# A change to a kernel

A Trainium2 kernel in raw Bass. Each change is traced through the code before it is run; then its result is given, and at the end why.

## The inputs

From the reference program:

~~~python
D_MODEL = 1024
BATCH = 1
SEQ = 256
DEPTH = 1
MEM_LEN = 256
MLA_NOPE = 128
MLA_ROPE = 64
MLA_V = 128
MLA_HEADS = D_MODEL // MLA_V
MLA_KV_RANK = 256
GLA_HEADS = 4
GLA_DK = D_MODEL // 2 // GLA_HEADS
GLA_DV = D_MODEL // GLA_HEADS
GLA_GATE_RANK = 16
GLA_GATE_NORMALIZER = 16.0
GLA_CHUNK = 64
MEM_HEADS = 4
MEM_DQK = 64
MEM_DV = D_MODEL // MEM_HEADS
N_BRANCHES = 3
D_FF = 4 * D_MODEL
ATTN_BLOCK = 128
ROPE_THETA = 10000.0
EPS = 1e-6
IN_SPLITS = (
    MLA_HEADS * (MLA_NOPE + MLA_ROPE),
    MLA_KV_RANK,
    MLA_ROPE,
    GLA_HEADS * GLA_DK,
    GLA_HEADS * GLA_DK,
    GLA_HEADS * GLA_DV,
    GLA_GATE_RANK,
    GLA_HEADS * GLA_DV,
    MEM_HEADS * MEM_DQK,
    N_BRANCHES * D_MODEL,
)
D_IN = sum(IN_SPLITS)
GRID_W = 64
CTX_LEN = 256
HEAD_DIM = 64
A_HEADS = 8
A_KV_HEADS = 2
A_GROUPS = A_HEADS // A_KV_HEADS
B_HEADS = 8
B_KV_HEADS = 2
B_GROUPS = B_HEADS // B_KV_HEADS
WINDOW = 128
BLOCK = 128
D_FF_2 = 2816
CONV_WIDTH = 3
LN_EPS = 1e-5
N_MOD = 6
def setup_inputs(seed=0):
    out = dict(first_inputs(seed))
    for name, value in second_inputs(seed + 1).items():
        if name != "x":
            out[name + "_2"] = value
    return out
def setup_inputs(seed=0):
    import zlib
    import numpy as np
    out = dict(_drawn_inputs(seed))
    spreads = {}
    factors = {'g_mix': 4.041,
     'b_gate': 8.0,
     'g_ckv': 8.0,
     'g_q_nope': 8.0,
     'g_k_nope': 8.0,
     'g_q_rope': 8.0,
     'g_k_rope': 8.0,
     'b_gla_gate': 8.0,
     'g_gla_out': 8.0,
     'g_mem': 8.0,
     'g_q_mem': 8.0,
     'g_k_mem': 8.0,
     'g_ffn': 3.334,
     'ctx_2': 8.0,
     'c_ctx_2': 6.141,
     'b_mod_2': 5.738,
     'b_in_2': 8.0,
     'attn_sink_2': 8.0,
     'q_norm_g_2': 8.0,
     'k_norm_g_2': 8.0,
     'w_branch_b_2': 2.958,
     'ln1_b_2': 2.876,
     'conv_b_2': 8.0,
     'ln2_b_2': 2.85}
    for name, (base, spread) in spreads.items():
        noise = np.random.default_rng([zlib.crc32(name.encode()), seed]).standard_normal(out[name].shape)
        drawn = base * np.exp(spread * noise) if base else spread * noise
        out[name] = jnp.asarray(drawn.astype(out[name].dtype))
    for name, factor in factors.items():
        out[name] = (out[name] * factor).astype(out[name].dtype)
    return out
~~~

## The kernel

This version passes the check below. Parts that the changes do not touch are left out, as marked.

~~~python
from contextlib import ExitStack
import numpy as np
import concourse.bass as bass
import concourse.mybir as mybir
F32 = mybir.dt.float32
F32R = mybir.dt.float32r
I32 = mybir.dt.int32
I8 = mybir.dt.int8
ALU = mybir.AluOpType
ACT = mybir.ActivationFunctionType
AX = mybir.AxisListType
P = 128
D = 1024
SEQ = 256
# ... lines 15 to 27 left out
HEADS, KVH, HD = 8, 2, 64
GROUP = HEADS // KVH
FF2 = 2816
FT2 = FF2 // P
GRID_W = 64
# ... lines 33 to 67 left out
class Plan:
    def __init__(self):
        self.no, self.unit, self.landed, self.cols = {}, {}, [], []
        loads = [0] * RING
        for i, (name, kts, per_unit) in enumerate(panels()):
            self.no[name], self.unit[name] = i, len(self.landed)
            for u in range(len(self.landed), len(self.landed) + kts // UNIT):
                loads[u % RING] += 16 * per_unit
                self.landed.append(loads[u % RING])
                self.cols.append(NARROW.get(name, COLS))
# ... lines 78 to 80 left out
PLAN = Plan()
def uses(names, banks=2):
    return {n: (i % banks, i // banks) for i, n in enumerate(names)}
GATE_COLS = {"gate1": (16, ("mod.4", "mod.5")), "gate2": (40, ("mod.10", "mod.11"))}
AB_KEYS, AB_QUERIES = 5, 6
# ... lines 86 to 94 left out
MLA_PAIRS, AB_PAIRS = H_MLA // 2, HEADS * T
# ... lines 96 to 104 left out
def t_names():
# ... lines 106 to 114 left out
    out += g("x2", 4) + g("qA", 2) + g("kA", 2)
    out += pairs_t("AB", AB_PAIRS, {AB_GATE: g("gate1", 2), AB_KEYS: g("kB", 2), AB_QUERIES: g("qB", 2)})
# ... lines 117 to 119 left out
def attention_t(name, n, extra={}):
    out = []
    for i in range(n + 1):
        if i < n:
            out.append(f"{name}.PT{i}")
        if i >= 1:
            out.append(f"{name}.O{i - 1}")
# ... lines 127 to 133 left out
T_USE = uses(t_names())
S_USE = uses([f"MEM.{i}" for i in range(H_MEM)] + ["gla.0.0", "gla.0.1", "gla.off"]
             + [f"gla.{s}.{t}" for s in range(1, 8) for t in range(T)]
             + [f"MLA.{i}" for i in range(H_MLA)] + [f"AB.{i}" for i in range(2 * HEADS * T)])
LT_ORDER = ["me", "h", "y", "hc", "h2", "x2", "oab", "ym", "x3"]
class Room:
# ... lines 140 to 142 left out
        self.at = at
# ... lines 144 to 146 left out
    def here(self):
        return Room(self.at)
    def stationary(self):
        return Room(-(-(self.at - self.FIRST) // self.TILE) * self.TILE + self.FIRST)
def hybrid_kernel(nc, a, out):
    ctx = ExitStack()
    with ctx:
        def sem(name):
            return ctx.enter_context(nc.semaphore(name))
        def sb(name, shape, dt=F32, room=None):
            room = base if room is None else room
            v = nc.alloc_sbuf_tensor_at(name, shape, dt, offset=room.at)
            room.take(int(np.prod(shape[1:])) * (1 if dt is I8 else 4))
            return v
        base = Room(16512)
        acc = [ctx.enter_context(nc.psum_tensor(f"acc{i}", [P, T, COLS], F32)) for i in range(2)]
        tb = [ctx.enter_context(nc.psum_tensor(f"turned{i}", [P, COLS], F32)) for i in range(2)]
# ... lines 164 to 168 left out
        lta = [sb(f"lta_{n}", [P, KT, SEQ], F32R) for n in ("hi", "lo")]
# ... lines 170 to 172 left out
        vcol = sb("vcol", [P, 96])
        ccol = sb("ccol", [P, 4, 2 * FT2])
        modc = sb("modc", [P, 48])
        modx = sb("modx", [P, 16])
        ln1c = sb("ln1c", [P, 16])
        x3c = sb("x3c", [P, 16])
        strip_cols = sb("strip_cols", [P, 3])
        one_col, strips = strip_cols[:, 0:1], strip_cols[:, 1:3]
# ... lines 181 to 186 stand in the diff
        prob = sb("prob", [P, 2, COLS])
        probT = sb("probT", [P, 2, COLS])
        work = sb("work", [P, T, D])
        stat = sb("stat", [P, 8, 16])
        soft = sb("soft", [P, 4, 10])
        gains = sb("gains", [P, 6 * 64 + DV_GLA + HEADS])
        ROWS, at = {}, 0
        for name, n in (("g_mem", 8), ("g_mix", 8), ("g_ffn", 8), ("g_ckv", 2), ("c_2", 8), ("c_ctx_2", 8),
# ... lines 195 to 200 left out
        GAIN, at = {}, 0
        for name, n in (("g_q_rope", 64), ("g_k_rope", 64), ("g_q_mem", 64), ("g_k_mem", 64), ("q_norm_g_2", 64),
                        ("k_norm_g_2", 64), ("g_gla_out", DV_GLA), ("attn_sink_2", HEADS)):
            GAIN[name] = gains[:, at:at + n]
            at += n
        shared = base.stationary()
        one = shared.here()
        arena = sb("arena", [P, 20736], F32, one)
        ckT = [sb(f"ckT_{n}", [P, 2, SEQ], F32R, one) for n in ("hi", "lo")]
# ... lines 210 to 219 left out
        gqT, gkT = ar(4096, H_GLA, SEQ), ar(5120, H_GLA, SEQ)
        mqT, mkT = ar(4096, 2, SEQ), ar(4608, 2, SEQ)
        decay = ar(6144, H_GLA, SEQ)
# ... lines 223 to 231 left out
        zb, ze = ar(11264, H_GLA, SEQ), ar(12288, H_GLA, SEQ)
        zflag = ar(13312, H_GLA * T, P)
        wg, aT = ar(14336, 512), ar(14848, SEQ)
# ... lines 235 to 238 left out
        gqd, gkd = ar(18592, H_GLA, SEQ), ar(19616, H_GLA, SEQ)
        qnT, knT = ar(15360, H_MLA, SEQ), ar(17408, H_MLA, SEQ)
        qrT, kpT = ar(19456, H_MLA // 2, SEQ), ar(20480, SEQ)
# ... lines 242 to 248 left out
        ltb = [sb(f"ltb_{n}", [P, KT, SEQ], F32R, shared) for n in ("hi", "lo")]
        last = shared.here()
        kvx = sb("kvx", [P, T, COLS], F32, shared)
        two = shared.stationary()
        msum = [work[:].rearrange("p t (j c) -> p (t j) c", c=COLS), turn]
        ff = [sb(f"ff_{n}", [P, D_FF // P, SEQ], F32R, two) for n in ("hi", "lo")]
        up = [prob, probT]
        later = shared.stationary()
# ... lines 257 to 264 stand in the diff
        inverse_row = sb("inverse_row", [P, P], F32, three)
        ym = work
        four = later.here()
        lnrow = sb("lnrow", [P, 2, D], F32, four)
        actT = [sb(f"act_{n}", [P, FT2, SEQ], F32R, four) for n in ("hi", "lo")]
        upv = [prob, probT]
        conv = [sb("conv", [P, 4, SEQ], F32, four)[:], work[:, 0].rearrange("p (j s) -> p j s", j=4)]
        sig = sb("sig", [P, 2, SEQ], F32, last)
        tap = sb("tap", [P, 4, 4], F32, last)
# ... lines 274 to 276 left out
        t_full = [sem(f"turned_full{i}") for i in range(2)]
        t_free = [sem(f"turned_free{i}") for i in range(2)]
# ... lines 279 to 293 left out
        def ev(name):
            if name not in once:
                once[name] = sem(name)
            return once[name]
        def rope(eng, done, y1, y2, x1, x2, cos, sin, tmp):
            done(eng.tensor_tensor(y1, x1, cos, ALU.mult))
            done(eng.tensor_tensor(tmp, x2, sin, ALU.mult))
            done(eng.tensor_tensor(y1, y1, tmp, ALU.subtract))
# ... lines 302 to 304 left out
        def heads(v, n):
            return v.rearrange("p (h c) -> p h c", h=n)
# ... lines 307 to 313 left out
        def keys(eng, done, br):
            k0, x0 = 768 * br + 512, 256 * br
            for t in range(T):
                turned_keys = heads(work[:, t, 512:640], KVH)
                rope_2d(eng, done, turned_keys, heads(qkv[:, t, k0:k0 + 128], KVH), KVH, t, work[:, t, 640:1024])
                for j, src in enumerate((turned_keys, heads(kvx[:, t, x0:x0 + 128], KVH))):
                    done(eng.tensor_copy(kdup[:, j, t, :].rearrange("p (h e c) -> p h e c", e=2, c=HD),
                                         src.unsqueeze(2).broadcast_to([P, KVH, 2, HD])))
            eng.sem_inc(ev(("kA_normed", "kB_normed")[br]), 1)
        def queries(eng, done, br, t):
            src = heads(qkv[:, t, 768 * br:768 * br + 512], HEADS)
            rope_2d(eng, done, heads(work[:, t, 0:512], HEADS), src, HEADS, t, work[:, t, 640:1024])
        def normed(t):
# ... lines 327 to 335 stand in the diff
        def lt_done(name, g=3):
            return 4 * LT_ORDER.index(name) + g + 1
        block = ctx.enter_context(nc.Block())
        def rows(w, k):
            return w[k * UNIT * P:(k + 1) * UNIT * P, :].rearrange("(k p) n -> p k n", p=P)
        def loads_of(name, k):
            w, w2 = a["w_in"], a["w_in_2"]
            kind, c = name.rstrip("0123456789"), int("".join(ch for ch in name if ch.isdigit()) or 0)
# ... lines 344 to 367 left out
        def _(sp):
            for t in range(T):
                sp.dma_start(memx[:, t], a["mem"][t * P:(t + 1) * P, :]).then_inc(ev(f"mem{t}_landed"), 16)
            def bias_load(name):
                n = n_gate[name]
                sp.wait_ge(bias_used, n + 1)
                if name == "CX":
                    for j, first in enumerate((512, 1280)):
# ... lines 376 to 382 left out
            def panel(name):
                for k in range(units_of(name)):
# ... lines 385 to 388 left out
                    if name == "DN1" and k == RING:
                        sp.wait_ge(ev("x3_residual"), 1)
                        for i, v in enumerate(("ln2_g_2", "ln2_b_2")):
# ... lines 392 to 401 left out
            for name in PLAN.no:
# ... lines 403 to 411 left out
                elif name.startswith("UP"):
# ... lines 413 to 428 left out
                if name == "MK1":
                    for k, src in enumerate((a["conv_w_2"][0], a["conv_w_2"][1], a["conv_w_2"][2], a["conv_b_2"])):
                        sp.dma_start(vrow[1 + k // 2][44 * (k % 2):44 * (k % 2) + 44, :],
                                     src.rearrange("(r c) -> r c", c=P)).then_inc(ev("conv_rows_landed"), 16)
                    for k, vec in enumerate(("ln1_g_2", "ln1_b_2")):
# ... lines 434 to 437 left out
                if name == "G00":
                    b, k = T_USE["qr.1"]
                    sp.wait_ge(t_full[b], k + 1)
                    sp.dma_start(ar(8192, T, D), a["ctx_2"].rearrange("(t p) d -> p t d", p=P))\
                      .then_inc(ev("ctx_landed"), 16)
                if name == "OUT1":
                    b, k = T_USE["ym.3"]
                    sp.wait_ge(t_full[b], k + 1)
                    for i, v in enumerate(("ln1_g_2", "ln1_b_2")):
                        sp.dma_start(lnrow[:, i], a[v].partition_broadcast(P)).then_inc(ev("ln1_landed"), 16)
            for t in range(T):
                for g in range(2):
                    part = slice(COLS * g, COLS * g + COLS)
# ... lines 451 to 454 left out
        def _(pool):
            order = Order(pool, pool_order)
            order.done(pool.memset(ident[:], 0.0))
            pool.affine_select(out=ident[:], in_=ident[:], compare_op=ALU.not_equal, fill=1.0, base=0,
# ... lines 459 to 463 left out
            pool.affine_select(out=keep_past[:], in_=keep_past[:], compare_op=ALU.is_ge, fill=NEG, base=0,
                               pattern=[[-1, P]], channel_multiplier=1)
            pool.affine_select(out=keep_next[:], in_=keep_next[:], compare_op=ALU.is_ge, fill=NEG, base=0,
# ... lines 467 to 475 left out
            for half in range(P // GRID_W):
                lane = slice(GRID_W * half, GRID_W * half + GRID_W)
                for t in range(T):
                    order.done(pool.memset(stat[lane, 7, t:t + 1], float(P // GRID_W * t + half)))
                order.done(pool.iota(stat[lane, 7, 2:3].bitcast(I32), pattern=[[0, 1]], base=0, channel_multiplier=1))
            pool.sem_inc(ev("grid_ready"), 1)
            for n, s in enumerate((64, 32, 16, 8, 4, 2, 1)):
                odd = gmask[:, n, :].rearrange("p (m e w) -> p m e w", e=2, w=s)[:, :, 1, :]
                order.done(pool.memset(odd, 1))
                order.done(pool.affine_select(out=odd, in_=odd, compare_op=ALU.is_ge, fill=0.0, base=0,
# ... lines 486 to 539 left out
            pool.wait_ge(t_full[b], k + 1)
# ... lines 541 to 545 left out
            def conv_product(c, i=None):
# ... lines 547 to 552 left out
                hi, lo = (v[:, 2 * c:2 * c + 2, :] if i is None else v[:, bass.ds(4 * i + 2 * c, 2), :] for v in actT)
                pool.tensor_tensor(lo, cv[:, 2:4], hi.bitcast(F32), ALU.subtract).then_inc(conv_mul, 1)
# ... lines 555 to 563 left out
        def _(pe):
            pe.sem_inc(unit_used, RING)
            def unit(name, k, lhs, n=COLS, first_kt=None, i=None, per=0, tokens=range(T), announce=False):
# ... lines 567 to 569 left out
                last = k == units_of(name) - 1
# ... lines 571 to 596 left out
            def t_begin(name):
                b, k = T_USE[name]
                pe.wait_ge(t_free[b], k + 1)
# ... lines 600 to 615 left out
            def attend(name, n, scores, blocks, values, fill_a=None, fill_b=None, after=None):
# ... lines 617 to 620 left out
                for i in range(n + 1):
# ... lines 622 to 635 left out
                    if i >= 1:
                        b, k = T_USE[f"{name}.PT{i - 1}"]
                        pe.wait_ge(t_free[b], k + 2)
# ... lines 639 to 642 left out
            def attend_pairs(name, n, scores, blocks, values, fill_units, after=None, fill_rest=None):
                def score(p):
                    banks = [s_begin(f"{name}.{2 * p + e}") for e in range(2)]
# ... lines 646 to 651 left out
                for p in range(n):
# ... lines 653 to 663 left out
                    for e in range(2):
                        b, k = T_USE[f"{name}.PT{2 * p + e}"]
                        pe.wait_ge(t_free[b], k + 2)
# ... lines 667 to 685 left out
            def mod_turn(c):
                b, k = T_USE[f"mod.{c}"]
                pe.wait_ge(t_free[b], k + 2)
# ... lines 689 to 727 left out
            pe.wait_ge(t_free[b], k + 2)
# ... lines 729 to 743 left out
            for name in ("mqT", "mkT"):
                b, k = T_USE[name]
                pe.wait_ge(t_free[b], k + 2)
            def mem_scores(h, bank):
                lane = slice(64 * (h % 2), 64 * (h % 2) + 64)
# ... lines 749 to 766 left out
            for g in ("gqT.0", "gqT.1", "gkT.0", "gkT.1"):
                b, k = T_USE[g]
                pe.wait_ge(t_free[b], k + 2)
# ... lines 770 to 841 left out
            for g in ("kn.2", "kn.3"):
                b, k = T_USE[g]
                pe.wait_ge(t_free[b], k + 2)
            def mla_scores(p, banks):
                last = [None, None]
                for t in range(T):
                    for e in range(2):
                        pe.matmul(banks[e][:, P * t:P * t + P * (t + 1)], qnT[:, 2 * p + e, P * t:P * t + P],
                                  knT[:, 2 * p + e, 0:P * (t + 1)], start=True, stop=False)
                    for e in range(2):
                        lane = slice(64 * e, 64 * e + 64)
                        last[e] = pe.matmul(banks[e][:, P * t:P * t + P * (t + 1)], qrT[lane, p, P * t:P * t + P],
                                            kpT[lane, 0:P * (t + 1)], start=False, stop=True)
                return last
# ... lines 856 to 886 left out
            def up_turn(c, i=None):
                pe.wait_ge(up_done, c + 1 + (2 * i if i is not None else 0))
                for g in range(2):
                    b, k = T_USE[f"WU{c}.{g}"]
                    pe.wait_ge(t_free[b], k + 1 + (2 * i if i is not None else 0))
                    for kk in range(2):
                        for t in range(T):
                            ins = pe.transpose(tb[b][:, 256 * kk + P * t:256 * kk + P * t + P],
                                               up[c % 2][:, t, P * (2 * g + kk):P * (2 * g + kk) + P], ident[:])
                    ins.then_inc(t_full[b], 1)
# ... lines 897 to 916 left out
            for c in range(2):
                for k in range(D_FF // P // UNIT):
# ... lines 919 to 930 left out
                    if c == 0 and k % 2 == 0:
                        for g in range(2):
                            b, n = T_USE[f"WU{k // 2}.{g}"]
                            pe.wait_ge(t_free[b], n + 2)
# ... lines 935 to 943 left out
            def turn_keys(br, groups=range(KVH)):
                name = ("kA", "kB")[br]
# ... lines 946 to 953 left out
            def turn_queries(br, groups=range(2)):
                name = ("qA", "qB")[br]
# ... lines 956 to 964 left out
            def turned(*names):
                for g in names:
                    b, k = T_USE[g]
                    pe.wait_ge(t_free[b], k + 2)
            for k in range(4):
                if k == 1:
                    turn_queries(0)
                elif k == 3:
                    turn_keys(0)
                unit("IN2", k, lta)
            turned("kA.0", "kA.1", "qA.0", "qA.1")
            def ab_pair(p):
                return p // (HEADS // 2 * T), p % (HEADS // 2 * T) // T, p % T
            def ab_scores(p, banks):
# ... lines 979 to 987 stand in the diff
                for kt in range(4):
                    v = qkv[:, kt, 768 * br + 640:768 * br + 768] if kt < 2 else \
                        kvx[:, kt - 2, 256 * br + 128:256 * br + 256]
                    for e in range(2):
                        pe.matmul(bank[HD * e:HD * e + HD, 0:P], v[:, group:group + HD],
                                  probT[:, e, P * kt:P * kt + P], start=(kt == 0), stop=(kt == 3))
                pe.wait_ge(ev("ab_sums"), p + 1)
                for e in range(2):
                    ins = pe.matmul(bank[HD * e:HD * e + HD, P:2 * P],
                                       soft[:, (2 * p + e) % 4, 8:9].broadcast_to([P, HD]), ident[:],
# ... lines 998 to 1018 left out
            def ab_turn(i, g):
                if i == AB_GATE:
                    gate_rows("gate1", (g,))
                elif i == AB_KEYS:
                    turn_keys(1, (g,))
                elif i == AB_QUERIES:
# ... lines 1025 to 1066 left out
            def conv_turn(c, i=None):
                s, k = PLAN.bank(f"UP{c}")
                pe.wait_ge(panel_out[s], k + 2 + (i if i is not None else 0))
                for g in range(2):
                    b, k = T_USE[f"UP{c}.{g}"]
                    pe.wait_ge(t_free[b], k + 1 + (2 * i if i is not None else 0))
                    for kk in range(2):
                        for t in range(T):
                            ins = pe.transpose(tb[b][:, 256 * kk + P * t:256 * kk + P * t + P],
                                               upv[c % 2][:, t, P * (2 * g + kk):P * (2 * g + kk) + P], ident[:])
                    ins.then_inc(t_full[b], 1)
# ... lines 1078 to 1094 left out
        def _(act):
            order = Order(act, act_order)
            def split(u, i=None, per=0, landings=0):
# ... lines 1098 to 1102 left out
                act.copy(whi[:, s, :, 0:n], raw[:, s, :, 0:n]).then_inc(hi_ready, 1)
            cursor = [0]
            def ahead(pos):
                while cursor[0] < min(pos + AHEAD, PLAN.units):
                    split(cursor[0])
                    cursor[0] += 1
            def panel_wait(name, du=0):
                act.wait_ge(unit_used, RING + last_unit(name) + 1 + du)
            def evac(name, dst, n=COLS, func=ACT.Copy):
                ahead(last_unit(name) + 1)
                panel_wait(name)
                s, _ = PLAN.bank(name)
                act.activation(dst, acc[s][:, :, 0:n], func).then_inc(panel_out[s], 1)
            def lt_act(name, lt, groups=range(4), before=None):
                for g in groups:
# ... lines 1118 to 1120 left out
                    act.wait_ge(t_free[b], k + 2)
                    act.copy(lt[0][:, 2 * g:2 * g + 2, :].rearrange("p a b -> p (a b)"), turn[:, g % 2])\
# ... lines 1123 to 1126 left out
            def t_out(name, dst, n=COLS, scale=1.0, parts=None):
                b, k = T_USE[name]
                act.wait_ge(t_full[b], k + 1)
                act.activation(dst, tb[b][0:(parts or P), 0:n], ACT.Copy, scale=scale).then_inc(t_free[b], 1)
            def attend(name, n, exps, at_scores, at_turn, blocks, after=None):
                def exp(i):
                    ahead(at_scores(i))
                    g = STEPS[name][0] + i
                    b, _ = S_USE[f"{name}.{i}"]
# ... lines 1136 to 1138 left out
                for i in range(n):
                    ahead(at_turn(i))
                    if i >= 2:
                        b, k = T_USE[f"{name}.O{i - 2}"]
                        act.wait_ge(t_full[b], k + 1)
# ... lines 1144 to 1148 left out
            def attend_pairs(name, n, exps, first, units, blocks, between=None, after=None):
                def exp(p):
                    for e in range(2):
                        i = 2 * p + e
                        g = STEPS[name][0] + i
                        b, _ = S_USE[f"{name}.{i}"]
# ... lines 1155 to 1158 left out
                for p in range(n):
                    ahead(first + units(p))
                    if p >= 1:
                        b, k = T_USE[f"{name}.O{p - 1}"]
                        act.wait_ge(t_full[b], k + 1)
# ... lines 1164 to 1185 left out
            def normed_memory(name, dst, n):
# ... lines 1187 to 1189 left out
                s, _ = PLAN.bank(name)
# ... lines 1191 to 1220 left out
            act.copy(ckT[0][:].rearrange("p a b -> p (a b)"), turn[:, 0]).then_inc(ev("ckT_hi"), 1)
# ... lines 1222 to 1227 left out
            def mem_after(i):
                if i == 0:
                    evac("V1", gv[:, :, COLS:2 * COLS])
                elif i < 3:
# ... lines 1232 to 1250 left out
            act.wait_ge(t_full[b], k + 1)
            ahead(last_unit("Q0") + 1)
            for name, dst, f in (("gqT", gqT, DK_GLA ** -0.5), ("gkT", gkT, 1.0)):
                for g in range(2):
                    t_out(f"{name}.{g}", dst[:, 2 * g:2 * g + 2, :].rearrange("p a b -> p (a b)"), scale=f)
            u0 = PLAN.unit["Q1"]
            for s in range(1, 9):
# ... lines 1258 to 1267 left out
                elif s in (6, 8):
# ... lines 1269 to 1283 left out
            for t in range(T):
                for g in range(2):
                    t_out(f"go.{2 * t + g}", og[:, t, 2 * g:2 * g + 2, :].rearrange("p a b -> p (a b)"))
# ... lines 1287 to 1290 left out
            act.wait_ge(t_free[b], k + 2)
# ... lines 1292 to 1303 left out
            for g in range(4):
                ahead(PLAN.unit["G11"] + g)
                t_out(f"qn.{g}", qnT[:, 2 * g:2 * g + 2, :].rearrange("p a b -> p (a b)"), scale=col("g_q_nope"))
            for g in range(2):
                t_out(f"qr.{g}", qrT[:, 2 * g:2 * g + 2, :].rearrange("p a b -> p (a b)"))
            t_out("kp", kpT, 256)
            for g in range(4):
                t_out(f"kn.{g}", knT[:, 2 * g:2 * g + 2, :].rearrange("p a b -> p (a b)"), scale=col("g_k_nope"))
            def mla_exps(i, slot, row, bank):
                for t, (first, n) in enumerate(((0, P), (P, 2 * P))):
# ... lines 1314 to 1337 left out
            def up_hi_of(c, i=None):
                d = 2 * i if i is not None else 0
                for g in range(2):
                    b, k = T_USE[f"WU{c}.{g}"]
                    act.wait_ge(t_full[b], k + 1 + d)
                    ft = 4 * c + 2 * g
                    dst = ff[0][:, ft:ft + 2, :] if i is None else ff[0][:, bass.ds(8 * i + ft, 2), :]
                    act.copy(dst.rearrange("p a b -> p (a b)"), tb[b][:]).then_inc(up_hi, 1)
            def up_relu(c, i=None):
                s, _ = PLAN.bank(f"WU{c}")
# ... lines 1348 to 1371 left out
                name, c = f"IN{3 + n}", COLS * n
                s, k = PLAN.bank(name)
                ahead(last_unit(name) + 1)
                act.wait_ge(panel_out[s], k + 2)
                act.activation(gate2[:, :, c:c + COLS], gate2[:, :, c:c + COLS], ACT.Sigmoid).then_inc(gate_sig, 1)
            def gate_row_out(name):
                for g in range(2):
# ... lines 1379 to 1392 stand in the diff
                    act.activation(soft[:, row, 6:7], GAIN["attn_sink_2"][:, h:h + 1], ACT.Exp,
                                   bias=soft[:, row, 2:3], scale=-1.0)
                return act.activation(prob[:, slot, :], bank[:], ACT.Exp, bias=soft[:, row, 2:3],
                                      scale=HD ** -0.5, accum_out=soft[:, row, 4:5])
            def ab_between(i):
                if i == 1:
                    sqrt("ab", stat[:, 2:4, :])
            def ab_after(i):
                if i == AB_KEYS:
                    keys_out(1)
                elif i == AB_QUERIES:
                    queries_out(1)
                elif i == AB_GATE:
# ... lines 1406 to 1410 left out
            def oab_hi(g):
                b, k = T_USE[f"AB.O{AB_SPAN * (g + 1) - 1}"]
                act.wait_ge(t_free[b], k + 2)
                act.copy(ltb[0][:, 2 * g:2 * g + 2, :], oabT[:, 2 * g:2 * g + 2, :]).then_inc(lt_hi, 1)
# ... lines 1415 to 1423 left out
            def x3_turned(t, g):
                n = 2 * t + g
                b, k = T_USE[f"x3.{n}"]
                if n < 3:
                    act.wait_ge(t_full[b], k + 1)
                    if n >= 2:
                        act.wait_ge(lt_ready, lt_done("x3", n - 2))
                    for j in range(4):
                        c, part = 4 * g + j, slice(P * j, P * j + P)
                        ins = act.activation(turn[:, n % 2, part], tb[b][:, part], ACT.Identity,
                                             bias=x3c[:, 8 + c:9 + c], scale=x3c[:, c:c + 1])
                    ins.then_inc(t_free[b], 1)
                act.wait_ge(t_free[b], k + 2)
                act.copy(ltb[0][:, 4 * g:4 * g + 4, P * t:P * t + P], turn[:, n % 2].rearrange("p (j s) -> p j s", j=4))\
# ... lines 1438 to 1451 left out
            def conv_of(c, i=None):
# ... lines 1453 to 1455 left out
                for j in range(4):
                    b, k = T_USE[f"UP{c}.{j // 2}"]
                    act.wait_ge(t_full[b], k + 1 + 2 * d)
                    act.activation(cv[:, j], tb[b][:, 256 * (j % 2):256 * (j % 2) + 256], ACT.Identity,
                                   bias=tap[:, 3, j:j + 1], scale=tap[:, 1, j:j + 1]).then_inc(conv_lin, 1)
                b, k = T_USE[f"UP{c}.0"]
                act.wait_ge(t_free[b], k + 2 + 2 * d)
                act.activation(sig[:], cv[:, 0:2], ACT.Sigmoid).then_inc(conv_sig, 1)
            def conv_hi(c, i=None):
# ... lines 1465 to 1467 left out
                act.copy(dst, conv[c % 2][:, 2:4]).then_inc(ev("conv_hi"), 1)
            def upv_out(c, i=None):
                s, _ = PLAN.bank(f"UP{c}")
                panel_wait(f"UP{c}", 8 * i if i is not None else 0)
                act.copy(upv[c % 2][:], acc[s][:]).then_inc(panel_out[s], 1)
# ... lines 1473 to 1489 left out
        def _(dve):
            order = Order(dve, dve_order)
            done = order.done
            for s in panel_out + t_free + s_free:
# ... lines 1494 to 1497 left out
            def split(u, i=None, per=0):
# ... lines 1499 to 1501 left out
                dve.tensor_tensor(wlo[:, s, :, 0:n], raw[:, s, :, 0:n], whi[:, s, :, 0:n].bitcast(F32), ALU.subtract)\
                   .then_inc(split_ready, 1)
            cursor = [0]
            def ahead(pos):
                while cursor[0] < min(pos + AHEAD, PLAN.units):
                    split(cursor[0])
                    cursor[0] += 1
# ... lines 1509 to 1526 left out
            def lt_dve(name, lt, scale=None, shift=None, groups=range(4), between=None):
                def low(g):
                    dve.wait_ge(lt_hi, lt_done(name, g))
                    dve.tensor_tensor(lt[1][:, 2 * g:2 * g + 2, :].rearrange("p a b -> p (a b)"), turn[:, g % 2],
                                      lt[0][:, 2 * g:2 * g + 2, :].bitcast(F32).rearrange("p a b -> p (a b)"),
                                      ALU.subtract).then_inc(lt_ready, 1)
                for g in groups:
# ... lines 1534 to 1536 left out
                    dve.wait_ge(t_full[b], k + 1)
                    if scale is None:
                        ins = dve.tensor_copy(turn[:, g % 2], tb[b][:])
                    else:
                        for kk in range(2):
                            half, c = slice(256 * kk, 256 * kk + 256), 2 * g + kk
# ... lines 1543 to 1548 left out
                    ins.then_inc(t_free[b], 1)
# ... lines 1550 to 1564 left out
            def mod_row(c):
                b, k = T_USE[f"mod.{c}"]
                dve.wait_ge(t_full[b], k + 1)
                dve.tensor_copy(modrow[:], tb[b][0:STRIP_ROWS, :]).then_inc(t_free[b], 1)
# ... lines 1569 to 1581 left out
            def mod_sums(c, pos):
                n = c - MOD_CTX
                if n >= MOD_LOOP + 2:
                    b, k = T_USE[f"mod.{c - 2}"]
                    dve.wait_ge(t_full[b], k + 1)
# ... lines 1587 to 1590 left out
            def mod_out(c):
                b, k = T_USE[f"mod.{c}" if c >= MOD_CTX else f"modt.{c}"]
                dve.wait_ge(t_full[b], k + 1)
# ... lines 1594 to 1596 left out
                dve.tensor_tensor(modc[:, 4 * c:4 * c + 4], m[:, :, 0], col("b_mod_2", 4 * c, 4), ALU.add)\
                    .then_inc(t_free[b], 1)
                dve.wait_ge(t_free[b], k + 2)
            def attend(name, n, maxima, sums, weigh, at_scores, at_turn, after=None):
# ... lines 1601 to 1607 left out
                for i in range(n + 1):
# ... lines 1609 to 1615 left out
                    if i >= 1:
                        b, k = T_USE[f"{name}.O{i - 1}"]
                        dve.wait_ge(t_full[b], k + 1)
                        weigh(i - 1, soft[:, (STEPS[name][0] + i - 1) % 4, 8:10], tb[b]).then_inc(t_free[b], 1)
                    if after:
                        after(i)
            def attend_pairs(name, n, maxima, sums, weigh, first, units, after=None, early_sums=False):
# ... lines 1623 to 1637 left out
                for p in range(n):
# ... lines 1639 to 1646 left out
                    dve.wait_ge(t_full[b], k + 1)
                    weigh(p, rows_of(p), tb[b]).then_inc(t_free[b], 1)
                    if after:
                        after(p)
            def vectors(g):
                b, k = T_USE[f"vec.{g}"]
                dve.wait_ge(t_full[b], k + 1)
# ... lines 1654 to 1661 left out
                dve.sem_inc(t_free[b], 1)
# ... lines 1663 to 1722 left out
            dve.wait_ge(t_full[b], k + 1)
# ... lines 1724 to 1737 left out
            for g in range(2):
                b, k = T_USE[f"z.{g}"]
                dve.wait_ge(t_full[b], k + 1)
# ... lines 1741 to 1743 left out
                ins.then_inc(t_free[b], 1)
                dve.wait_ge(t_free[b], k + 2)
# ... lines 1746 to 1768 left out
            dve.wait_ge(t_full[b], k + 1)
# ... lines 1770 to 1772 left out
            ins.then_inc(t_free[b], 1)
            dve.wait_ge(t_free[b], k + 2)
# ... lines 1775 to 1870 left out
            for g in ("gqT.0", "gqT.1", "gkT.0", "gkT.1"):
                b, k = T_USE[g]
                dve.wait_ge(t_free[b], k + 2)
            for s in range(1, 9):
# ... lines 1875 to 1886 left out
                elif s >= 3:
# ... lines 1888 to 1926 left out
            def mla_after(p):
# ... lines 1928 to 1930 left out
                elif p == 2:
# ... lines 1932 to 1934 left out
            def mix(c):
                part = slice(COLS * c, COLS * c + COLS)
                b, k = T_USE[f"MLA.O{MLA_PAIRS // 2 * (c + 1) - 1}"]
                dve.wait_ge(t_free[b], k + 2)
# ... lines 1939 to 1951 left out
            for c in range(2):
                name, part = f"WO{c}", slice(COLS * c, COLS * c + COLS)
# ... lines 1954 to 1975 left out
            def up_lo(c, i=None):
                for g in range(2):
                    b, _ = T_USE[f"WU{c}.{g}"]
                    ft = 4 * c + 2 * g
                    dve.wait_ge(up_hi, 2 * c + g + 1 + (4 * i if i is not None else 0))
                    hi, lo = (v[:, ft:ft + 2, :] if i is None else v[:, bass.ds(8 * i + ft, 2), :] for v in ff)
                    dve.tensor_tensor(lo.rearrange("p a b -> p (a b)"), tb[b][:],
                                      hi.bitcast(F32).rearrange("p a b -> p (a b)"), ALU.subtract)\
                        .then_inc(t_free[b], 1)
# ... lines 1985 to 2005 left out
            for c in range(2):
# ... lines 2007 to 2013 left out
                        ahead(PLAN.unit["WD0"] + MOD_TURN[n - 1])
                        mod_out(MOD_CTX + MOD_LOOP + n - 1)
                if c == 1:
                    ahead(PLAN.unit["IN0"] - 1)
                    mod_out(6 * D // COLS - 1)
                    lt_dve("x2", lta, modc[:, 8:16], modc[:, 0:8], (0, 1))
                name, part = f"WD{c}", slice(COLS * c, COLS * c + COLS)
                p = panel_wait(name)
# ... lines 2022 to 2028 stand in the diff
                        ahead(PLAN.unit["IN1"] + t)
                        queries(dve, done, 0, t)
                    dve.sem_inc(ev("qA_normed"), 1)
                elif c == 1:
                    keys(dve, done, 0)
            def norm_sums(t):
                for v, s, _, square in normed(t):
# ... lines 2036 to 2038 left out
            def ab_step(i):
                return i // (HEADS * T), 2 * (i % (HEADS * T) // (2 * T)) + i % 2, i // 2 % T
            def ab_maxima(i, s, bank):
                br, h, t = ab_step(i)
                if br == 0:
# ... lines 2044 to 2046 left out
                if br == 0:
                    return dve.tensor_scalar(s[:, 2:3], s[:, 0:1], -HD ** -0.5, GAIN["attn_sink_2"][:, h:h + 1],
                                             ALU.mult, ALU.min)
                return neg(s, 1, HD ** -0.5)
# ... lines 2051 to 2055 left out
            def ab_weigh(p, rows, bank):
                br, h, t = ab_step(2 * p)
                done(dve.tensor_copy(inverse_row[:], bank[:, P:2 * P]))
                return dve.tensor_tensor(oabT[:, 4 * br + h // 2, P * t:P * t + P], bank[:, 0:P], inverse_row[:], ALU.mult)
            def oab_lo(g):
                dve.wait_ge(lt_hi, lt_done("oab", g))
                dve.tensor_tensor(ltb[1][:, 2 * g:2 * g + 2, :], oabT[:, 2 * g:2 * g + 2, :],
                                  ltb[0][:, 2 * g:2 * g + 2, :].bitcast(F32), ALU.subtract).then_inc(lt_ready, 1)
            def ab_after(i):
                if i == 0:
                    for t in range(T):
                        dve.wait_ge(ev("ab_sq"), t + 1)
                        norm_sums(t)
                    var(stat[:, 2:4, :], HD).then_inc(ev("ab_var"), 1)
                elif i == 1:
                    inverse("ab", stat[:, 2:4, :])
                    dve.sem_inc(ev("ab_inverse"), 1)
                elif i == 2:
# ... lines 2074 to 2079 stand in the diff
                    oab_lo(i // AB_SPAN - 1)
                if i in IN_DONE:
                    c = IN_DONE.index(i)
                    biased(f"IN{3 + c}", gate2[:, :, COLS * c:COLS * c + COLS])
            def merge(br, c):
                name, part = f"B{'AB'[br]}{c}", slice(COLS * c, COLS * c + COLS)
                p = panel_wait(name)
                dve.wait_ge(gate_sig, 6 + 2 * br + 2)
                g = gate2[:, :, D * br + COLS * c:D * br + COLS * c + COLS]
                if br == 0:
                    frees(name, dve.tensor_tensor(ym[:, :, part], p[:], g, ALU.mult))
                else:
                    for e in range(2):
                        half = slice(256 * e, 256 * e + 256)
# ... lines 2094 to 2106 left out
            def residual(src, g, t):
                part = slice(COLS * g, COLS * g + COLS)
# ... lines 2109 to 2128 left out
            def first_half(gate, src):
                panel_wait(f"{src}0")
                for g in range(2):
                    b, k = T_USE[f"{gate}.{g}"]
                    dve.wait_ge(t_free[b], k + 2)
# ... lines 2134 to 2138 left out
            def normalized(t):
                spread_of("ln1", t)
                v = inverse_spread("ln1", t)
                for half in (slice(0, COLS), slice(COLS, D)):
                    dve.tensor_scalar(x[:, t, half], x[:, t, half], mean_of(t), v, ALU.subtract, ALU.mult)\
                       .then_inc(ev("x3_ready"), 1)
            def x3_low(t, g):
                n = 2 * t + g
                dve.wait_ge(lt_hi, lt_done("x3", n))
                part = slice(P * t, P * t + P)
                dve.tensor_tensor(ltb[1][:, 4 * g:4 * g + 4, part], turn[:, n % 2].rearrange("p (j s) -> p j s", j=4),
                                  ltb[0][:, 4 * g:4 * g + 4, part].bitcast(F32), ALU.subtract).then_inc(lt_ready, 1)
# ... lines 2151 to 2167 left out
            dve.wait_ge(t_full[b], k + 1)
            for j in range(4):
                c, part = 4 + j, slice(P * j, P * j + P)
                ins = dve.tensor_scalar(turn[:, 1, part], tb[b][:, part], x3c[:, c:c + 1], x3c[:, 8 + c:9 + c],
                                        ALU.mult, ALU.add)
            ins.then_inc(t_free[b], 1)
# ... lines 2174 to 2179 left out
            def conv_taps(c, i=None):
                d, cv = i if i is not None else 0, conv[c % 2]
                for pair in range(2):
                    b, _ = T_USE[f"UP{c}.{pair}"]
                    dve.wait_ge(conv_lin, 4 * c + 2 * pair + 2 + 8 * d)
                    for v, to, of in ((0, slice(1, SEQ), slice(0, SEQ - 1)), (2, slice(0, SEQ - 1), slice(1, SEQ))):
                        for e in range(2):
                            j = 2 * pair + e
                            ins = dve.scalar_tensor_tensor(cv[:, j, to], tb[b][:, 256 * e:256 * e + 256][:, of],
                                                           tap[:, v, j:j + 1], cv[:, j, to], ALU.mult, ALU.add)
                        done(ins)
                    dve.sem_inc(t_free[b], 1)
# ... lines 2192 to 2209 left out
            for t in range(T):
                for g in range(2):
                    part = slice(COLS * g, COLS * g + COLS)
                    for i, op in enumerate((ALU.mult, ALU.add)):
# ... lines 2214 to 2217 left out
            for t in range(T):
# ... lines 2219 to 2226 left out
                halves_of = (slice(0, COLS), slice(COLS, D))
# ... lines 2228 to 2255 left out
~~~

## The check

Each version is built for the chip and then run in the instruction-level simulator with its race detector on. The run must end, and the outputs must be finite and agree with the reference within bounds. A version can fail by a data race, a semaphore race, a deadlock, NaN or inf, wrong values, a read of memory that it has not written, or a refusal by the build. The simulator fills memory that was never written with NaN and refuses most reads of bytes that still belong to an earlier tile.

## Change 1, to the kernel above

~~~diff
--- before.py
+++ after.py
@@ -181,6 +181,7 @@
         sic = sb("sic", [P, 16])
         rot = sb("rot", [P, 2, T, 64])
         bias = sb("bias", [P, 2, COLS])
+        past_wm = base.here()
         wm = sb("wm", [P, KT // UNIT, UNIT, COLS])
         modrow = sb("modrow", [STRIP_ROWS, COLS])
         turn = sb("turn", [P, 2, COLS])
@@ -257,8 +258,11 @@
         gate_row = sb("gate_row", [P, D], F32, later)
         three = later.here()
         qkv = sb("qkv", [P, T, 1536], F32, three)
-        qT = [sb(f"qT_{b}", [P, HEADS // 2, SEQ], F32, three) for b in "ab"]
-        kT = [sb(f"kT_{b}", [P, KVH, 2 * SEQ], F32, three) for b in "ab"]
+        qT = [[sb(f"qT_{b}_{n}", [P, HEADS // 2, SEQ], F32R, r) for n in ("hi", "lo")]
+              for b, r in (("a", three), ("b", past_wm))]
+        kT = [[sb(f"kT_{b}_{n}", [P, KVH, 2 * SEQ], F32R, r) for n in ("hi", "lo")]
+              for b, r in (("a", three), ("b", past_wm))]
+        norm_room = sb("norm_room", [P, 4, 128], F32, three)
         kdup = sb("kdup", [P, 2, T, KVH * 2 * HD], F32, three)
         gate2 = sb("gate2", [P, T, 2 * D], F32, three)
         oabT = sb("oabT", [P, KT, SEQ], F32, three)
@@ -327,9 +331,9 @@
             room = oabT[:, 4 * t + 2:4 * t + 4, :].rearrange("p a b -> p (a b)")
             return ((heads(qkv[:, t, 768:1280], HEADS), stat[:, 2, 8 * t:8 * t + 8], "q_norm_g_2", heads(room, HEADS)),
                     (heads(qkv[:, t, 1280:1408], KVH), stat[:, 3, 2 * t:2 * t + 2], "k_norm_g_2",
-                     heads(qT[1][:, t, 0:128], KVH)),
+                     heads(norm_room[:, t], KVH)),
                     (heads(kvx[:, t, 256:384], KVH), stat[:, 3, 4 + 2 * t:6 + 2 * t], "k_norm_g_2",
-                     heads(qT[1][:, 2 + t, 0:128], KVH)))
+                     heads(norm_room[:, 2 + t], KVH)))
         BIASED = ["G20", "G21", "G10", "G11", "G00", "G01", "CX"] + [f"IN{c}" for c in range(7)]
         STEPS = {"MEM": (0, H_MEM), "MLA": (H_MEM, H_MLA), "AB": (H_MEM + H_MLA, 2 * HEADS * T)}
         n_gate = {n: i for i, n in enumerate(BIASED)}
@@ -979,9 +983,13 @@
                 br, hp, t = ab_pair(p)
                 if p == AB_PAIRS // 2:
                     turned("kB.0", "kB.1", "qB.0", "qB.1")
-                return [pe.matmul(banks[e][:, :], qT[br][64 * e:64 * e + 64, hp, P * t:P * t + P],
-                                  kT[br][64 * e:64 * e + 64, 2 * hp // GROUP, :], start=True, stop=True)
-                        for e in range(2)]
+                for j, (of_q, of_k) in enumerate(((0, 0), (1, 0), (0, 1))):
+                    last = []
+                    for e in range(2):
+                        lane = slice(HD * e, HD * e + HD)
+                        last.append(pe.matmul(banks[e][:, :], qT[br][of_q][lane, hp, P * t:P * t + P],
+                                              kT[br][of_k][lane, 2 * hp // GROUP, :], start=(j == 0), stop=(j == 2)))
+                return last
             def ab_values(p, bank):
                 br, hp, t = ab_pair(p)
                 group = HD * (2 * hp // GROUP)
@@ -1379,14 +1387,22 @@
                     t_out(f"{name}.{g}", gate_row[:, COLS * g:COLS * g + COLS])
             def keys_out(br):
                 for g in range(KVH):
-                    t_out(f"{('kA', 'kB')[br]}.{g}", kT[br][:, g, :])
+                    name = f"{('kA', 'kB')[br]}.{g}"
+                    b, k = T_USE[name]
+                    act.wait_ge(t_full[b], k + 1)
+                    act.copy(kT[br][0][:, g, :], tb[b][:]).then_inc(ev("keys_hi"), 1)
             def queries_out(br):
                 for g in range(2):
-                    t_out(f"{('qA', 'qB')[br]}.{g}", qT[br][:, 2 * g:2 * g + 2, :].rearrange("p a b -> p (a b)"))
-            ahead(PLAN.unit["IN2"] + 1)
+                    name = f"{('qA', 'qB')[br]}.{g}"
+                    b, k = T_USE[name]
+                    act.wait_ge(t_full[b], k + 1)
+                    act.copy(qT[br][0][:, 2 * g:2 * g + 2, :].rearrange("p a b -> p (a b)"), tb[b][:])\
+                        .then_inc(ev("queries_hi"), 1)
+            ahead(PLAN.unit["IN2"] + 2)
             queries_out(0)
+            ahead(PLAN.unit["IN2"] + 2)
+            keys_out(0)
             ahead(PLAN.unit["IN3"])
-            keys_out(0)
             def ab_exps(i, slot, row, bank):
                 br, h = i // (HEADS * T), 2 * (i % (HEADS * T) // (2 * T)) + i % 2
                 if br == 0:
@@ -2022,7 +2038,23 @@
                 frees(name, dve.tensor_tensor(x[:, :, part], x[:, :, part], p[:], ALU.add))
             ahead(PLAN.unit["IN0"] + 1)
             lt_dve("x2", lta, modc[:, 8:16], modc[:, 0:8], (2, 3))
+            def keys_low(br):
+                for g in range(KVH):
+                    b, _ = T_USE[f"{('kA', 'kB')[br]}.{g}"]
+                    dve.wait_ge(ev("keys_hi"), KVH * br + g + 1)
+                    dve.tensor_tensor(kT[br][1][:, g, :], tb[b][:], kT[br][0][:, g, :].bitcast(F32), ALU.subtract)\
+                       .then_inc(t_free[b], 1)
+            def queries_low(br):
+                for g in range(2):
+                    b, _ = T_USE[f"{('qA', 'qB')[br]}.{g}"]
+                    hi, lo = (v[:, 2 * g:2 * g + 2, :].rearrange("p a b -> p (a b)") for v in qT[br])
+                    dve.wait_ge(ev("queries_hi"), 2 * br + g + 1)
+                    dve.tensor_tensor(lo, tb[b][:], hi.bitcast(F32), ALU.subtract).then_inc(t_free[b], 1)
             for c in range(3):
+                if c == 2:
+                    ahead(PLAN.unit["IN2"] + 2)
+                    queries_low(0)
+                    keys_low(0)
                 biased(f"IN{c}", qkv[:, :, COLS * c:COLS * c + COLS])
                 if c == 0:
                     for t in range(T):
@@ -2074,6 +2106,10 @@
                     done(dve.scalar_tensor_tensor(x3c[:, 0:8], modc[:, 32:40], 1.0, ln1c[:, 0:8], ALU.add, ALU.mult))
                     done(dve.scalar_tensor_tensor(x3c[:, 8:16], modc[:, 32:40], 1.0, ln1c[:, 8:16], ALU.add, ALU.mult))
                     done(dve.tensor_tensor(x3c[:, 8:16], x3c[:, 8:16], modc[:, 24:32], ALU.add))
+                elif i == AB_KEYS:
+                    keys_low(1)
+                elif i == AB_QUERIES:
+                    queries_low(1)
                 elif i == AB_PAIRS // 2 - 1:
                     dve.wait_ge(ev("qB_normed"), 1)
                 if i % AB_SPAN == 0 and i > 0:
~~~

### Trace

1. Hunks in order.
 - `past_wm = base.here()` records the offset of `wm`.
 - `qT` and `kT` become hi/lo pairs in F32R. The "a" pairs sit in `three`, the "b" pairs in `past_wm`. `norm_room` is new.
 - `normed` uses `norm_room` in place of `qT[1]`.
 - `ab_scores` makes three accumulating matmuls per bank.
 - ACT `keys_out` and `queries_out` write hi and raise `keys_hi` and `queries_hi`. They no longer raise `t_free`. The `ahead` positions move.
 - DVE gets `keys_low` and `queries_low`, called at `c == 2`, `AB_KEYS` and `AB_QUERIES`. They write lo and raise `t_free`.

2. Do the "b" tensors spill past `wm`? `qT_b` is 2 × 4 × 256 × 4 = 8192 bytes and `kT_b` is 2 × 2 × 512 × 4 = 8192, in all 16384. `wm` holds KT × COLS = 8 × 512 floats, 16384 bytes. They end where `modrow` starts, so `turn`, `prob` and `probT` stay clear.

3. Can `wm` still be live? It feeds the modulation products. DVE runs `mod_out(6 * D // COLS - 1)`, the last column group, before `lt_dve("x2", ...)`. The "b" writes come at `AB_KEYS` = 5 and `AB_QUERIES` = 6, behind transposes that follow the IN panels made from x2. The chain DVE, PE, ACT orders them. The loads of `wm` are left out, but that last `mod_out` needs the last product.

4. Space. In `three`, the old `qT` + `kT` took 16384 bytes; the new "a" halves take 16384 and `norm_room` adds 4 × 128 × 4 = 2048. From `later`: 4096 + 12288 + 16384 + 2048 + 4096 + 16384 + 8192 + 512 = 64000. `ff` starts from the same `shared.stationary()` and takes 2 × 32 × 256 × 4 = 65536. The new extent is below one that already fits.

5. Does the 2048-byte shift create an overlap in time? Relative to `three`, `kdup` is now 30720–34816, `gate2` ends at 51200, `oabT` at 59392 and `inverse_row` at 59904. All of it still lies over `ff`, whose last reads precede the WD panels that DVE has waited for before x2. `lnrow` covers 0–8192, still only `qkv`, so its DMA after `ym.3` meets nothing new. `actT` and `conv` are written after the x3 phase, when attention and merge are finished.

6. `norm_room`: `heads(norm_room[:, t], KVH)` is [P, 2, 64] from 128 columns, with indices 0, 1 and 2, 3. The squares go there and DVE reads after `dve.wait_ge(ev("ab_sq"), t + 1)`. The writer goes through the same `normed` tuple, so write and read use the same address.

7. Legality. `act.copy(kT[br][0][:, g, :], tb[b][:])` moves 512 columns from PSUM to SBUF. The DVE subtract has one PSUM input and one SBUF input; the Trainium skill allows at most one tensor input from PSUM. Each `qT` group is 2 × 256 = 512 columns. Every matmul now takes F32R on both sides, over lanes 0–63 or 64–127, with 512 output columns in one bank. F32R outputs follow the pattern of `whi`/`wlo`. `past_wm` is not rounded by `stationary()`; the skill's operand rule is element alignment, which offsets in multiples of four meet. What `Room` itself demands is left out.

8. Accumulation. For bank e: j = 0 has start, j = 1 adds, j = 2 has stop. The two e use different banks, so one start does not clear the other's bits. The returned pair is the j = 2 matmuls; the skill says matmuls complete in program order, so an increment on them covers the earlier ones. The sum is hi·hi + lo·hi + hi·lo; only lo·lo is dropped, which is tiny.

9. Counts. Each use of a `turned` bank needs exactly one `t_free` increment: the old `t_out` gave it, now the low subtract does. `keys_hi` reaches 1, 2 for branch 0 and 3, 4 for branch 1; DVE waits `KVH * br + g + 1` = 1, 2, 3, 4. `queries_hi` is the same with `2 * br + g + 1`. Only ACT increments them, in order. PE's `turned(...)` waits `k + 2`, met by DVE's subtract, which itself waited for ACT's copy, so both halves are written before the scores. ACT and DVE read the same PSUM bank one after the other through that semaphore, so no bank collision.

10. Deadlock in branch 0? PE runs IN2 as unit 0, `turn_queries(0)`, unit 1, unit 2, `turn_keys(0)`, unit 3. The transposes need `qA_normed` (raised by DVE at c = 0) and `kA_normed` (raised inside `keys` at c = 1), both before DVE's c = 2 block. PE must pass units u2 to u2+2 before `turn_keys`; `ahead(PLAN.unit["IN2"] + 2)` splits everything below u2+2+AHEAD, which includes u2+2 for any AHEAD of at least 1, on both ACT and DVE.

11. Could that same `ahead` wait on PE too far forward? It adds one split over u2+1. If the ring equals AHEAD, the last split needs unit u2+1 used. PE reaches that after issuing `turn_queries(0)`, which needs only free banks and `qA_normed`, not the evacuation. Then `queries_out`, `queries_low`, banks free, `turn_keys`, `keys_out`, `keys_low`, unit 3, `biased("IN2")`. Had DVE put `biased("IN2")` first, the panel would have waited on unit 3 for ever; the block stands before it. The chain is acyclic.

12. Branch 1. DVE now frees kB in `ab_after(5)`, after `weigh(5)` has waited for `AB.O5`. Does O5 need a bank that kB holds? If kB stood before O5 in the turned order, PE would wait on DVE and DVE on O5. `pairs_t` and PE's call of `ab_turn` are left out, so the position is not decided on printed lines. If the extras follow O5, `PT12` waits for `keys_low(1)`, which needs only O5 and ACT's `keys_out(1)`. ACT waits for `AB.O{p - 1}` at each p, consistent with that order. The scores for pair 8 need `turned("kB.0", ...)`; DVE's steps 5 and 6 come before its step 7.

13. The `elif` chain: 5 and 6 are distinct from 0, 1, 2 and 7, so no existing arm is shadowed.

14. Weighing: sizes, lifetimes, counts and accumulation close. The riskiest new access is the "b" halves over `wm`, closed by the last `mod_out` before x2. The residual doubt is the place of kB and qB relative to O5 and O6, where a deadlock would arise. No printed line shows a fault, so the version is expected to pass.

Verdict before the run: it passes the check (chance of passing: 70 in 100).

### Result

The version passed the check.

## Why change 1 passed

A near version was refused by the build:

~~~text
AssertionError: SBUF tensor gate2_98 at offset=216704 size=16384 overflows SBUF (233088 > 229376)
  line 2286, in kernel: build(nc, {name: (arrays[f"in_{name}"].shape, mybir.dt.from_np(arrays[f"in_{name}"].dtype)) for name in _INS})
  line 2280, in build: hybrid_kernel(nc, views, out[0])
  line 264, in hybrid_kernel: gate2 = sb("gate2", [P, T, 2 * D], F32, three)
  line 158, in sb: v = nc.alloc_sbuf_tensor_at(name, shape, dt, offset=room.at)
~~~

From that version to this one:

~~~diff
--- before.py
+++ after.py
@@ -182,4 +182,5 @@
         rot = sb("rot", [P, 2, T, 64])
         bias = sb("bias", [P, 2, COLS])
+        past_wm = base.here()
         wm = sb("wm", [P, KT // UNIT, UNIT, COLS])
         modrow = sb("modrow", [STRIP_ROWS, COLS])
@@ -258,6 +259,8 @@
         three = later.here()
         qkv = sb("qkv", [P, T, 1536], F32, three)
-        qT = [[sb(f"qT_{b}_{n}", [P, HEADS // 2, SEQ], F32R, three) for n in ("hi", "lo")] for b in "ab"]
-        kT = [[sb(f"kT_{b}_{n}", [P, KVH, 2 * SEQ], F32R, three) for n in ("hi", "lo")] for b in "ab"]
+        qT = [[sb(f"qT_{b}_{n}", [P, HEADS // 2, SEQ], F32R, r) for n in ("hi", "lo")]
+              for b, r in (("a", three), ("b", past_wm))]
+        kT = [[sb(f"kT_{b}_{n}", [P, KVH, 2 * SEQ], F32R, r) for n in ("hi", "lo")]
+              for b, r in (("a", three), ("b", past_wm))]
         norm_room = sb("norm_room", [P, 4, 128], F32, three)
         kdup = sb("kdup", [P, 2, T, KVH * 2 * HD], F32, three)
~~~

The easiest place to break was space. The near version kept all four pairs in `three`: `qkv` 12288, `qT` 16384, `kT` 16384, `norm_room` 2048 and `kdup` 4096, in all 51200. Its message puts `gate2` at 216704, so `three` starts at 165504 and `gate2` ends at 233088, over 229376.

The lines that differ send the "b" pairs to `past_wm`, taking 16384 bytes out of `three`. Then `gate2` starts at 200320, `oabT` ends at 224896 and `inverse_row` at 225408, 3968 bytes under the limit. The rule is the builder's, from the message: a tensor must end within 229376.

The price is that the "b" halves lie on `wm`, which they fill exactly: 2 × 4096 + 2 × 4096 = 16384 = 8 × 512 × 4, up to `modrow`. The likely protection is order. `mod_out(6 * D // COLS - 1)` stands before `lt_dve("x2", lta, ...)` on DVE. The branch 1 transposes that feed `keys_out(1)` and `queries_out(1)` come during AB, after panels IN0 to IN2, which are made from x2. The other readers of `wm` are left out, but the race detector reported nothing. Nothing was run on a chip.

The trace in hindsight. The forecast was right. Steps 2, 3 and 4 decided it: the exact fit over `wm`, the modulation finished before x2, and 64000 bytes against `ff`'s 65536. From the message's base the new extent ends at 225408, which agrees. No step's conclusion proved false. Step 5 was loose in one clause: DVE runs `lt_dve("x2", ..., (0, 1))` before its `panel_wait` for WD1, so only x2's second half stands behind both WD panels; that wait still precedes the `IN` evacuations into `qkv`. Step 3 rested on left-out lines for the loads and other readers of `wm`; step 6 for the writer of `norm_room`; step 12 for the place of `kB` and `qB` in `pairs_t` and for the `ab_turn` calls. The pass settles step 12's open doubt: no deadlock arose there in this run. It also settles, for the build, step 7's doubt whether `Room` accepts `past_wm` without `stationary()`.

To carry over. When a change doubles buffers and moves some onto an older tensor to fit, add up the end offset of the last tensor in the room, then check that the borrowed bytes match in size and that the old tensor's last use is ordered before the first new write.
